# A change to a kernel

A Trainium2 kernel in raw Bass. Each change is traced through the code before it is run; then its result is given, and at the end why.

## The inputs

From the reference program:

~~~python
D_MODEL = 1024
BATCH = 1
SEQ = 256
DEPTH = 2
MIX_WIDTH = 2 * D_MODEL
RET_WIDTH = MIX_WIDTH // 4
SSD_WIDTH = MIX_WIDTH // 2
FOX_WIDTH = MIX_WIDTH // 4
RET_HEAD_DIM = 128
RET_HEADS = RET_WIDTH // RET_HEAD_DIM
SSD_HEAD_DIM = 64
SSD_HEADS = SSD_WIDTH // SSD_HEAD_DIM
SSD_GROUPS = 2
SSD_STATE = 128
CONV_K = 4
CONV_DIM = SSD_WIDTH + 2 * SSD_GROUPS * SSD_STATE
FOX_HEAD_DIM = 64
FOX_HEADS = FOX_WIDTH // FOX_HEAD_DIM
CHUNK = 128
Q_BLOCK = 128
ROPE_BASE = 10000.0
EPS = 1e-6
IN_SIZES = (RET_WIDTH, RET_WIDTH, RET_WIDTH, RET_WIDTH,
            CONV_DIM, SSD_HEADS, SSD_WIDTH,
            FOX_WIDTH, FOX_WIDTH, FOX_WIDTH, FOX_WIDTH,
            FOX_HEADS)
N_IN = sum(IN_SIZES)
IN_OFFSETS = tuple(int(v) for v in np.cumsum(IN_SIZES)[:-1])
GRID_W = 64
CTX_LEN = 256
CONV_DIM_2 = 512
CONV_K_2 = 31
MLSTM_HEADS = 4
MLSTM_DIM = 1024
MLSTM_HEAD_DIM = MLSTM_DIM // MLSTM_HEADS
MLSTM_CHUNK = 64
M_INIT = -1e30
ATTN_HEADS = 8
ATTN_KV_HEADS = 2
def setup_inputs(seed=0):
    out = dict(first_inputs(seed))
    for name, value in second_inputs(seed + 1).items():
        if name != "x":
            out[name + "_2"] = value
    return out
def setup_inputs(seed=0):
    import zlib
    import numpy as np
    out = dict(_drawn_inputs(seed))
    spreads = {}
    factors = {'norm_g': 5.324,
     'conv_b': 6.723,
     'd_skip': 9.439,
     'ssd_norm_g': 8.0,
     'b_forget': 3.666,
     'norm1_w_2': 7.552,
     'norm2_w_2': 6.51,
     'branch_gate_b_2': 8.0,
     'conv_dw_b_2': 8.0,
     'conv_ln_w_2': 8.0,
     'conv_ln_b_2': 8.0,
     'mlstm_norm_w_2': 8.0,
     'q_norm_w_2': 8.0,
     'k_norm_w_2': 8.0,
     'ffn_conv_b_2': 7.051}
    for name, (base, spread) in spreads.items():
        noise = np.random.default_rng([zlib.crc32(name.encode()), seed]).standard_normal(out[name].shape)
        drawn = base * np.exp(spread * noise) if base else spread * noise
        out[name] = jnp.asarray(drawn.astype(out[name].dtype))
    for name, factor in factors.items():
        out[name] = (out[name] * factor).astype(out[name].dtype)
    return out
~~~

## The kernel

This version passes the check below. Parts that the changes do not touch are left out, as marked.

~~~python
from contextlib import ExitStack
import numpy as np
import concourse.bass as bass
from concourse import mybir
F32 = mybir.dt.float32
F32R = mybir.dt.float32r
I32 = mybir.dt.int32
ALU = mybir.AluOpType
ACT = mybir.ActivationFunctionType
AX_X = mybir.AxisListType.X
P = 128
D = 1024
KT = D // P
SEQ = 256
# ... lines 15 to 26 left out
CONV_K, CONV_T = 4, 12
# ... lines 28 to 34 left out
TT = CTX + SEQ
# ... lines 36 to 54 left out
def shape_constants():
# ... lines 56 to 93 left out
    low = (p[:, None] <= p[None, :])
# ... lines 95 to 110 left out
def parameter_columns(a):
    cols = np.zeros((P, len(GROUPS), P), np.float32)
    for g, group in enumerate(GROUPS):
        l = int(group[-1]) if group != "p0" else 0
        at = 0
        for name, n in PARAM_ROWS[group]:
            name, _, part = name.partition(":")
# ... lines 118 to 141 left out
FOX_BANKS, WO_BANKS, FOXO_BANKS = (0, 1, 2), (3, 4, 5), (6, 7)
# ... lines 143 to 145 left out
def conditioning_slots():
    slots = {(blk, l): [("ada", blk, l, s) for s in range(12 * blk)] for blk in (1, 2) for l in range(DEPTH)}
    first = slots[1, 0][4:8] + slots[1, 0][0:4]
# ... lines 149 to 162 left out
    late = slots[2, 1]
# ... lines 164 to 166 left out
def conditioning_streams(slot):
    _, blk, l, s = slot
    return (0,) if blk == 1 else (1, 2) if l == 0 or s < 8 else (1,)
def weight_slots(w):
    def conditioning(slot):
        _, blk, l, s = slot
        a = w["w_ada_t"] if blk == 1 else w["ada_w_2_t"]
        return slot, [(2, 0, D, a[l, s * 256:(s + 1) * 256, :].rearrange("(k p) n -> p k n", p=P))]
    first, hosts = conditioning_slots()
# ... lines 176 to 182 left out
    for name, parts in main:
# ... lines 184 to 186 left out
def main_slots(w):
# ... lines 188 to 204 left out
        for part, off, n in (("fv", FV, 2), ("xbc", XBC, 6), ("rq", RQ, 2), ("rk", RK, 2), ("fq", FQ, 2), ("fk", FK, 2)):
            for s in range(n):
                yield whole((part, l, s), w["w_in"], l, off + s * 256)
        for part, s in SSD_GATES:
# ... lines 209 to 212 left out
    for l in range(DEPTH):
# ... lines 214 to 218 left out
        for part, off, n in (("mk", MK, 4), ("aq", AQ, 2), ("mq", MQ, 4), ("mv", MV, 4)):
# ... lines 220 to 227 left out
        for b, (name, nk) in enumerate((("w_conv_out_2", 4), ("w_attn_out_2", 4), ("w_mlstm_out_2", 8))):
            gate = (0, 2, 1)[b]
            for s in range(4):
                gates.append(whole(("bg", l, b, s), w["w_in_2"], l, BG + gate * D + s * 256))
                outs.append((("bo", l, b, s), head_rows(l, s)) if b == 1 else whole(("bo", l, b, s), w[name], l, s * 256, nk=nk))
# ... lines 233 to 236 left out
            yield whole(("wo", 2, l, s, 0), w["w_out_2"], l, s * 256)
        for s in range(11):
            yield whole(("upa", l, s), w["ffn_w_up_2"], l, s * 256)
            yield whole(("upg", l, s), w["ffn_w_up_2"], l, D_FF + s * 256)
        for s in range(4):
# ... lines 242 to 247 stand in the diff
def split_part(name):
    if name[0] in ("rq", "rk", "xbc", "fq", "fk", "z", "rg", "fg"):
        return "one", name[1]
    if name[0] in ("cug", "cua", "mk", "aq", "mq"):
        return "mix", name[1]
# ... lines 253 to 260 left out
    if name[0] == "bo":
# ... lines 262 to 267 left out
RING, RING_OPEN = 5, 3
# ... lines 269 to 271 left out
def ring_places(names):
    kept = {name: l for l in range(DEPTH) for name in kept_slots(l)}
    order, last = list(range(RING)), [None] * RING
    places, prior, ahead_of_kept = [], [], {}
# ... lines 276 to 283 left out
        last[r] = name
# ... lines 285 to 295 left out
    def step(self, *names):
        self.n += 1
        for name in names:
            self.found[name] = (self.key, self.n)
        return self.sems[self.key], 1
    def wait_ge(self, sem, value):
        if self.seen.get(id(sem), 0) < value:
            self.eng.wait_ge(sem, value)
            self.seen[id(sem)] = value
def program(nc, w, out, known):
# ... lines 306 to 308 left out
    with ctx:
        def sb(name, shape, dt=F32):
            return ctx.enter_context(nc.sbuf_tensor(name, shape, dt))
        ps = ctx.enter_context(nc.psum_tensor("ps", [P, 8, 512], F32))
        xcT = sb("xcT", [P, KT, TT])
        def under(shape, at=0):
            with ExitStack() as inner:
                if at:
                    inner.enter_context(nc.sbuf_tensor(f"ahead_{len(laid)}_{at}", [P, at], F32))
                return inner.enter_context(nc.sbuf_tensor(f"parts_{len(laid)}_{at}", shape, F32R))
        LINE, ASIDE = 128, 48
        laid = [0]
        one_high, one_low = under([P, KT, SEQ], KT * SEQ + ASIDE), under([P, KT, SEQ], ASIDE)
        laid.append(1)
        h_low, h_low_late = under([P, KT, TT]), under([P, KT, TT], ASIDE)
# ... lines 324 to 329 left out
        w_high = sb("w_high", [P, SPLIT_BUFS, KT, P], F32R)
# ... lines 331 to 335 left out
        mk_high = under([P, 2, TT])
# ... lines 337 to 343 left out
        def small(name, parts):
            at, n = SMALL[name]
            return smalls[0:parts, at:at + n]
        dskip = small("dskip", P).rearrange("p (l t) -> p l t", l=DEPTH)
        rbias, nega = small("rbias", ROWS), small("nega", ROWS)
        mgb = small("mgb", ROWS).rearrange("p (l g) -> p l g", l=DEPTH)
        N_ARENA = 27040
        MIXED_AT, ROW_PARTS_AT = 15152 + LINE, 23088 + LINE
# ... lines 352 to 357 stand in the diff
        mixed_low = under([P, 16, SEQ], MIXED_AT)
        row_parts = under([P, CAUSAL], ROW_PARTS_AT)[0:ROWS, :]
        ssd_highs = under([P, 4, SEQ], V1_AT), under([P, 4, SEQ], RETP_AT)
        att_high, att_low = under([P, 4, TT], EM_AT), under([P, 4, TT], AQ_AT)
        mh_high, mh_low = (under([P, 4, TT]), under([P, 4, TT], MO_AT)), under([P, KT, TT], MQ_AT)
        mq_highs = under([P, 2, TT], MO_AT + 512), under([P, 2, TT], EM_AT + 512)
        mq_high = mq_highs[0:1] + 3 * mq_highs[1:2]
        mq_low, mk_low = mh_low, under([P, KT, TT], MK_AT)
        h_high = {"one": one_high, "mix": under([P, KT, TT], MV_AT), "gate": under([P, KT, TT], PB_AT), "up": under([P, KT, TT], FREE_AT)}
        BACK = CTX - ASIDE
        h_high_late = {"mix": under([P, KT, TT], MV_AT + ASIDE), "gate": under([P, KT, TT], PB_AT - BACK), "up": under([P, KT, TT], FREE_AT - BACK)}
        FREE_HIGH, ODD_PADS, ODD_COLUMNS, EVEN_PADS, EVEN_COLUMNS = 23680, 13440, 17536, 11264, 15488
        down_high = [[high[:, k, :] for at, n in ((FREE_HIGH, 6), (ODD_PADS, 4), (ODD_COLUMNS, 4), (EVEN_PADS, 4), (EVEN_COLUMNS, 4))
                      for high in [under([P, n, TT], at + aside)] for k in range(n)] for aside in (0, ASIDE)]
        att_high_late = under([P, 4, TT], EM_AT - BACK)
        mh_high_late = under([P, 4, TT], ASIDE), under([P, 4, TT], MO_AT - BACK)
        laid.append(1)
        merged_high, merged_low = (under([P, 4, TT], CACC_AT), under([P, 4, TT], AQ_AT)), under([P, KT, TT], MK_AT)
        a_parts = under([P, 2, TT])[0:ROWS, :, :]
# ... lines 377 to 382 stand in the diff
        class Carve:
            def __init__(self, at=0):
                self.at = at
            def __call__(self, *shape, parts=P):
                n = int(np.prod(shape))
                a = arena[0:parts, self.at:self.at + n]
# ... lines 389 to 453 left out
        def high_parts_of(phase, l):
            return h_high_late[phase] if l and phase in h_high_late else h_high[phase]
# ... lines 456 to 538 left out
        half_no = {half: n for n, half in enumerate(split_halves)}
# ... lines 540 to 552 left out
        def half_high(n):
            nk, columns = half_size(n)
            if columns == 2 * P:
                return w_high[:, n % SPLIT_BUFS, :, :].rearrange("p a b -> p (a b)").rearrange("p (k n) -> p k n", n=columns)
            return w_high[:, n % SPLIT_BUFS, 0:nk, 0:columns]
        def half_low(n):
            (name, j), (nk, columns) = split_halves[n], half_size(n)
            place = ring_low[:, place_of[slot_of[name]], :].rearrange("p (k n) -> p k n", k=KT)
            if columns == 2 * P:
                return place[:, j * nk:(j + 1) * nk, :]
            return place[:, 0:nk, j * P:j * P + columns]
# ... lines 564 to 568 left out
        def when(name):
            if known is None:
                return sems["pe"], 0
            key, value = known[name]
            return sems[key], value
        @block.sync
        def _(sync):
# ... lines 576 to 582 left out
            def load_slot(n):
                name, parts = slots[n]
                if prior_of[n] is not None and prior_of[n][0] == "kept":
                    kept_l = prior_of[n][1]
                    sp.wait_ge(*when(("h_high", "gate", kept_l, KT - 1)))
                    sp.wait_ge(*when(("used", ("bg", kept_l, 0, GATES_WHOLE - 1))))
                elif prior_of[n] is not None:
                    sp.wait_ge(*when(("used", prior_of[n])))
                for nk, c0, nn, src, *place in parts:
                    k0, p0, p1 = (place + [0, 0, P][len(place):])[0:3]
# ... lines 593 to 624 left out
        def _(tensor):
# ... lines 626 to 629 left out
            def unit(name, banks=None):
                banks = banks or rotation[0]
                b = banks[turn_of.get(banks, 0) % len(banks)]
                turn_of[banks] = turn_of.get(banks, 0) + 1
                if bank_owner[b] is not None:
                    pe.wait_ge(*when(("read", bank_owner[b])))
                bank_owner[b] = name
                units[name] = b
                return ps[:, b, :]
            def take(name):
                pe.wait_ge(*when(("slot", name)))
                return slot_view(name)
            def mm(o, a, b, first=True, last=True):
                return tensor.matmul(o, a, b, start=first, stop=last)
            def strip(o, wt, j, rhs, nk=KT, first=True, last=True, k0=0):
                for k in range(nk):
# ... lines 646 to 657 stand in the diff
                strips_of[parts, k0] = strips_of.get((parts, k0), 0) + 1
                if steady:
# ... lines 660 to 666 stand in the diff
                    for k in range(nk):
                        pe.wait_ge(*when(("w_low", n)))
                        i = mm(o, half_low(n)[:, k, :], high_tile(k), False, last and k == nk - 1)
                    return i
                for tiles in (range(nk - late), range(nk - late, nk)):
# ... lines 672 to 678 stand in the diff
                        pe.wait_ge(*when(("w_low", n)))
                        mm(o, half_low(n)[:, k, :], high_tile(k), False, False)
                if ahead_of_last is not None:
                    ahead_of_last()
                for k in range(nk):
                    pe.wait_ge(*when(("h_low",) + parts + (k0 + k,)))
                    i = mm(o, half_high(n)[:, k, :], low[:, k0 + k, lo:end], False, last and k == nk - 1)
                return i
# ... lines 687 to 711 left out
            def first_layer(l):
# ... lines 713 to 718 left out
                pe.wait_ge(*when(("rms1", l)))
                group_spread(u, rms1[:, 0:SEQ // 4], SEQ).then_inc(*pe.step(("full", ("nb1", l))))
                def project_half(part, s, j, banks=None):
                    name = (part, l, s)
                    if j == 0:
# ... lines 724 to 730 stand in the diff
                    project_half(part, s, 1, banks)
                def project(part, n):
                    for s in range(n):
                        project_slot(part, s)
                def project_tok(part, n):
                    for s in range(n):
                        wt = take((part, l, s))
                        u = unit((part, l, s))
                        for b in range(2):
# ... lines 740 to 742 left out
                            if b:
                                i.then_inc(*pe.step(("used", (part, l, s)), ("full", (part, l, s))))
                def project_values(s, tiles):
# ... lines 746 to 754 left out
                    if tiles[-1] == KT - 1:
                        i.then_inc(*pe.step(("used", name), ("full", name)))
# ... lines 757 to 766 left out
                i.then_inc(*pe.step(("used", ("dtf", l)), ("full", ("dtf", l))))
# ... lines 768 to 843 left out
                def fox_scores(pair):
                    pe.wait_ge(*when(("fq", l, pair // 4)))
                    pe.wait_ge(*when(("fk", l, pair // 4)))
                    us = [unit(("foxs", l, pair + e), FOX_BANKS) for e in range(2)]
# ... lines 848 to 852 left out
                    for e in range(2):
# ... lines 854 to 856 left out
                        mm(us[e][:, P:CAUSAL], head, row_parts[:, 0:SEQ], False, True).then_inc(*pe.step(("full", ("foxs", l, h))))
# ... lines 858 to 863 left out
                    tensor.transpose(u[:, SEQ:CAUSAL], s[:, SEQ:CAUSAL], ident).then_inc(*pe.step(("full", ("foxt", l, h))))
                def fox_values(pair):
                    unit(("foxo", l, pair // 2), FOXO_BANKS)
                    pe.wait_ge(*when(("fv", l, pair // 4)))
                    us = [ps[e * 64:(e + 1) * 64, units[("foxo", l, pair // 2)], 0:SEQ] for e in range(2)]
# ... lines 869 to 894 left out
                def project_out(s, half, j):
# ... lines 896 to 901 left out
                    i.then_inc(*pe.step(("used_half", half_no[name, j]), *([("full", ("wo1", l, s, half)), ("used", name)] if j else [])))
# ... lines 903 to 947 left out
            def second_layer(l):
# ... lines 949 to 997 left out
                def project_strip(part, t, lo, branch=(), **ahead):
                    name = (part, l) + branch + (t // 2,)
                    take(name)
                    strip_name = (part, l) + branch + (t,)
                    u = unit(strip_name)
                    i = split_strip(u[:, lo:TT], name, t % 2, lo, **ahead)
                    i.then_inc(*pe.step(("full", strip_name), ("used", name), ("used_half", half_no[name, t % 2])))
                def project_slot(part, s, lo, branch=()):
                    for j in range(2):
                        project_strip(part, 2 * s + j, lo, branch)
# ... lines 1008 to 1010 left out
                def project_values(n, banks=tuple(range(8))):
# ... lines 1012 to 1018 left out
                    halves = [half_no[name, k // 4] for k in range(KT)]
                    for k in range(KT):
                        pe.wait_ge(*when(("h_high", "back", l, k)))
                        pe.wait_ge(*when(("w_high", halves[k])))
                        mm(o, h_keep[:, k, at:at + P], half_high(halves[k])[:, k % 4, :], k == 0, False)
                    for k in range(KT):
                        pe.wait_ge(*when(("h_low", "back", l, k)))
                        mm(o, low_parts_of("back", l)[:, k, at:at + P], half_high(halves[k])[:, k % 4, :], False, False)
                    for k in range(KT):
                        pe.wait_ge(*when(("w_low", halves[k])))
                        i = mm(o, h_keep[:, k, at:at + P], half_low(halves[k])[:, k % 4, :], False, k == KT - 1)
                    i.then_inc(*pe.step(("full", ("mv", l, s, b2)), ("used", name), ("used_half", halves[0]), ("used_half", halves[KT - 1])))
# ... lines 1031 to 1123 left out
                def project_mo(t):
# ... lines 1125 to 1129 left out
                    i.then_inc(*pe.step(("full", ("mo", l, t)), ("used", name), ("used_half", half_no[name, t % 2])))
                att_scores(0)
                for n in range(len(jobs)):
                    todo = quarters(n, len(jobs))
                    first = 1 if n else len(todo)
# ... lines 1135 to 1207 left out
                def branch_gate(n):
                    b, s = n // 4, n % 4
                    project_slot("bg", s, lo, (b,))
                branch_gate(0)
                branch_gate(1)
                for t in range(KT):
                    m_turn(t)
                u = unit(("lnq", l))
                for t in range(DW_T):
# ... lines 1217 to 1222 stand in the diff
                for b, (high, low, parts) in enumerate(((ln_tiles, ln_low, ("ln", l)), (att_tiles, att_low, ("att", l)), (mh_tiles, mh_low, ("mh", l)))):
                    for s in range(4):
                        if 4 * b + s == 0:
                            branch_gate(2)
                        elif 1 < 4 * b + s < 11:
# ... lines 1228 to 1233 stand in the diff
                            i.then_inc(*pe.step(("used_half", half_no[name, j]), ("full", ("bo", l, b, 2 * s + j)), ("used", name)))
                merged_tiles = [merged_highs[l][k // 4][:, k % 4, :] for k in range(KT)]
                for s in range(4):
                    name = ("wo", 2, l, s, 0)
                    take(name)
                    if s < 3 or lo:
                        for j in range(2):
                            u = unit(("wo2", l, 2 * s + j))
                            i = split_strip(u[:, lo:TT], name, j, lo, merged_low, high=merged_tiles)
                            i.then_inc(*pe.step(("used_half", half_no[name, j]), ("full", ("wo2", l, 2 * s + j)), ("used", name)))
                        continue
                    us = [[unit(x) for x in (("wo2", l, 2 * s + j, 0), ("wo2", l, 2 * s + j))] for j in range(2)]
                    for j in range(2):
                        i = split_strip(us[j][0][:, 0:CTX], name, j, 0, merged_low, end=CTX, high=merged_tiles)
                        i.then_inc(*pe.step(("full", ("wo2", l, 2 * s + j, 0))))
                    i = split_strip(us[0][1][:, 0:SEQ], name, 0, CTX, merged_low, high=merged_tiles, ahead_of_last=lambda: half_sums(l, 1, 0))
                    i.then_inc(*pe.step(("used_half", half_no[name, 0]), ("full", ("wo2", l, 2 * s))))
                    i = split_strip(us[1][1][:, 0:SEQ], name, 1, CTX, merged_low, high=merged_tiles, ahead_of_lows=lambda: half_spread(l, 1, 0))
                    i.then_inc(*pe.step(("used_half", half_no[name, 1]), ("full", ("wo2", l, 2 * s + 1)), ("used", name)))
                def first_up():
                    wt = take(("upa", l, 0))
                    us = [unit(("upa", l, j)) for j in range(2)]
                    for e in range(2):
                        c = slice(e * CTX, e * CTX + SEQ)
                        for j in range(2):
                            for k in range(KT):
# ... lines 1260 to 1264 left out
                                i = mm(us[j][:, c], wt[:, k, j * P:(j + 1) * P], normed(l, 1)[:, k, c], k == 0, k == KT - 1)
                            if e:
                                i.then_inc(*pe.step(("full", ("upa", l, j)), ("used", ("upa", l, 0))))
                if lo:
                    norm(1, lo)
# ... lines 1270 to 1276 stand in the diff
                            continue
                        wt = take((part, l, s))
                        norm_spread(1, lo)
                        for j in range(2):
                            u = unit((part, l, j))
# ... lines 1282 to 1284 left out
                            i.then_inc(*pe.step(("full", (part, l, j)), ("used", (part, l, s))))
                def last_down():
# ... lines 1287 to 1293 left out
                    for part in range(2):
                        name = ("down", l, 3, part)
                        take(name)
                        for j in range(2):
                            strip_half(part, j, 0)
                            i = strip_half(part, j, 1)
                            i.then_inc(*pe.step(("used_half", half_no[name, j]), *([("used", name)] if j else [])))
# ... lines 1301 to 1305 left out
                    i.then_inc(*pe.step(("used_half", half_no[name, 0]), ("full", names[0][1])))
                    i = strip_half(2, 1, 1, ahead_of_lows=lambda: half_spread(l + 1, 0, 0))
                    i.then_inc(*pe.step(("used_half", half_no[name, 1]), ("used", name), ("full", names[1][1])))
                for s in range(4):
# ... lines 1310 to 1312 left out
                    us = [unit(("down", l, 2 * s + j)) for j in range(2)]
# ... lines 1314 to 1329 left out
        def _(scalar):
# ... lines 1331 to 1336 left out
            def high_parts(phase, n):
                while split_next[0] <= min(n, last_half[phase]):
# ... lines 1339 to 1341 left out
                    if m >= SPLIT_BUFS:
                        a.wait_ge(*when(("used_half", m - SPLIT_BUFS)))
                    scalar.activation(half_high(m), half_raw(m), ACT.Copy).then_inc(*a.step(("w_high", m)))
# ... lines 1345 to 1347 left out
            def first_layer(l):
# ... lines 1349 to 1359 left out
                one = ("one", l)
# ... lines 1361 to 1369 left out
                for s in range(2):
# ... lines 1371 to 1373 left out
                    scalar.activation(v1[:, :, s * 256:(s + 1) * 256], bank(("rv", l, s)).rearrange("p (a b) -> p a b", a=2), ACT.Copy).then_inc(*a.step(("v1", l, s), read(("rv", l, s))))
# ... lines 1375 to 1389 left out
                for s in range(2):
                    high_parts(one, half_no[("xbc", l, 0), s])
                    a.wait_ge(*when(full(("fv", l, s))))
                    scalar.activation(fv[:, :, s * 256:(s + 1) * 256], bank(("fv", l, s)).rearrange("p (a b) -> p a b", a=2), ACT.Copy).then_inc(*a.step(("fv", l, s), read(("fv", l, s))))
# ... lines 1394 to 1396 left out
                        scalar.activation(xconv[:, t, :], xconv[:, t, :], ACT.Silu, bias=col(g1, "conv_b")[:, t:t + 1]).then_inc(*a.step(("xconv", l, t)))
                def swap_halves(part, i2, x):
                    key, x = f"swapped_{part}{i2}", x[:, 2 * i2:2 * i2 + 2, :].rearrange("p a b -> p (a b)")
                    a.wait_ge(*when(("raw" + part, l, i2)))
                    if l:
                        a.wait_ge(*when(("ssdv", l - 1, KT - 1)))
# ... lines 1403 to 1408 stand in the diff
                    a.wait_ge(*when(full(("xbc", l, s))))
                    if l:
                        a.wait_ge(*when(("foxv", l - 1, FOX_HEADS - 1)))
                        a.wait_ge(*when(("foxpT", l - 1, FOX_HEADS - 1)))
                        a.wait_ge(*when(("pads", l)))
                    scalar.activation(xpad[:, 2 * s:2 * s + 2, CONV_K - 1:], bank(("xbc", l, s)).rearrange("p (a b) -> p a b", a=2), ACT.Copy).then_inc(*a.step(("xpad", l, s), read(("xbc", l, s))))
                    convolved(*CONVOLVED.get(("xbc", s), ()))
                for part, dst, scale in (("rq", q1, 1.0), ("rk", k1, RET_DH ** -0.5)):
                    for s in range(2):
                        high_parts(one, half_no[(part, l, s), 1] + 2)
# ... lines 1419 to 1422 left out
                        scalar.activation(dst[:, 2 * s:2 * s + 2, :].rearrange("p a b -> p (a b)"), bank((part, l, s)), ACT.Copy, scale=scale).then_inc(*a.step(("raw" + part[1], l, s), read((part, l, s))))
                        swap_halves(part[1], s, dst)
                        convolved(*CONVOLVED.get((part, s), ()))
                for s in range(2):
                    high_parts(one, half_no[("fq", l, s), 1] + 2)
                    a.wait_ge(*when(full(("fq", l, s))))
                    scalar.activation(fqT[:, 2 * s:2 * s + 2, :], bank(("fq", l, s)).rearrange("p (a b) -> p a b", a=2), ACT.Copy, scale=FOX_DH ** -0.5).then_inc(*a.step(("fq", l, s), read(("fq", l, s))))
                convolved(*CONVOLVED["fq", 1])
                for s in range(2):
                    high_parts(one, half_no[("fk", l, s), 1] + 2)
                    a.wait_ge(*when(full(("fk", l, s))))
                    scalar.activation(fkT[:, 2 * s:2 * s + 2, :], bank(("fk", l, s)).rearrange("p (a b) -> p a b", a=2), ACT.Copy).then_inc(*a.step(("fk", l, s), read(("fk", l, s))))
                for b in range(2):
                    for half in range(2):
                        a.wait_ge(*when(full(("xst", l, b, half))))
                        a.wait_ge(*when(("roped", l, "k", 1)))
                        scalar.activation(xs_tok[:, b, half * 512:(half + 1) * 512], bank(("xst", l, b, half)), ACT.Copy).then_inc(*a.step(("xst", l, b, half), read(("xst", l, b, half))))
# ... lines 1440 to 1451 left out
                def u_done(t):
                    a.wait_ge(*when(("u", l, t)))
                    a.wait_ge(*when(("retv", l, RET_HEADS - 1)))
                    scalar.activation(mixed_high(t), mixed[:, t, :], ACT.Copy, scale=col(g1, "ssd_norm_g")[:, t:t + 1]).then_inc(*a.step(("h_high", "wo1", l, t)))
# ... lines 1456 to 1484 left out
                scalar.activation(last_gate, bank(("fg", l, 1)), ACT.Copy).then_inc(*a.step(("fg_raw", l), read(("fg", l, 1))))
                def mixed_highs(*tiles):
                    for t in tiles:
                        a.wait_ge(*when(("mixed", l, t)))
                        scalar.activation(mixed_high(t), mixed[:, t, :], ACT.Copy).then_inc(*a.step(("h_high", "wo1", l, t)))
                for h in range(FOX_HEADS):
# ... lines 1491 to 1495 left out
                    scalar.activation(fox_pT[:, h % 2, :], bank(("foxt", l, h))[:, 0:CAUSAL], ACT.Copy).then_inc(*a.step(("foxpT", l, h), read(("foxt", l, h))))
                    high_parts(mixing, half_no[("wo", 1, l, 0, 0), 0] + h + 2)
                    if h == 3:
                        a.wait_ge(*when(full(("ssdr", l))))
                        scalar.activation(rms1, bank(("ssdr", l))[:, 0:SEQ], ACT.Copy).then_inc(*a.step(("ssdr", l), read(("ssdr", l))))
# ... lines 1501 to 1550 left out
            def second_layer(l):
# ... lines 1552 to 1561 left out
                def half_norms(i2):
                    added = ("x2", l, 0) if i2 else ("x2", l - 1, 1)
                    load_root()
                    a.wait_ge(*when(("used", ("bg", l, 2, 3) if i2 else ("upg", l - 1, 10))))
# ... lines 1566 to 1576 left out
                def norm(i2, lo, streams):
# ... lines 1578 to 1585 left out
                    a.wait_ge(*when(("used", ("bg", l, 2, 3))))
# ... lines 1587 to 1597 left out
                scalar.activation(ak, bank(("ak", l)), ACT.Copy).then_inc(*a.step(("akraw", l), read(("ak", l))))
                a.wait_ge(*when(full(("av", l))))
                scalar.activation(av.rearrange("p a b -> p (a b)"), bank(("av", l)), ACT.Copy).then_inc(*a.step(("av", l), read(("av", l))))
# ... lines 1601 to 1604 left out
                scalar.activation(g_raw, bank(("mgraw", l)), ACT.Copy).then_inc(*a.step(("g_raw", l), read(("mgraw", l))))
# ... lines 1606 to 1613 left out
                def keys(t):
                    high_parts(mix, half_no[("mk", l, t // 2), t % 2] + 2)
                    a.wait_ge(*when(full(("mk", l, t))))
                    scalar.activation(mk[:, t, :], bank(("mk", l, t)), ACT.Copy, scale=M_DH ** -0.5).then_inc(*a.step(("mk", l, t), read(("mk", l, t))))
# ... lines 1618 to 1633 left out
                for t in range(4):
                    high_parts(mix, half_no[("aq", l, t // 2), t % 2] + 2)
                    a.wait_ge(*when(full(("aq", l, t))))
                    scalar.activation(aq[:, t, lo:TT], bank(("aq", l, t))[:, lo:TT], ACT.Copy).then_inc(*a.step(("aqraw", l, t), read(("aq", l, t))))
# ... lines 1638 to 1642 left out
                for t in range(KT):
                    high_parts(("back", l), half_no[("mq", l, t // 2), t % 2] + 2)
                    a.wait_ge(*when(full(("mq", l, t))))
                    scalar.activation(mq[:, t, lo:TT], bank(("mq", l, t))[:, lo:TT], ACT.Copy).then_inc(*a.step(("mq", l, t), read(("mq", l, t))))
# ... lines 1647 to 1651 left out
                    if t >= 4:
                        for name in ahead_of_kept[l]:
                            a.wait_ge(*when(("used", name)))
                        for k in range(2 * t - 8, 2 * t - 6):
                            a.wait_ge(*when(("h_high", "mix", l, k)))
                            scalar.activation(h_keep[:, k, :], high_parts_of("mix", l)[:, k, :].bitcast(F32), ACT.Copy).then_inc(*a.step(("h_high", "back", l, k)))
                high_parts(("back", l), half_no[("mv", l, 1), 0])
                def values(quarter):
                    s, b2, b = quarter // 4, quarter // 2 % 2, quarter % 2
                    if b:
                        a.wait_ge(*when(full(("mv", l, s, b2))))
                        scalar.activation(mv[:, 2 * b2:2 * b2 + 2, s, 0:M_DH], bank(("mv", l, s, b2)).rearrange("p (a b) -> p a b", a=2), ACT.Copy).then_inc(*a.step(("mv", l, s, b2), read(("mv", l, s, b2))))
# ... lines 1664 to 1679 left out
                def turned(n):
                    h, c0, nk = jobs[n]
                    for b in range(2):
# ... lines 1683 to 1685 left out
                        scalar.activation(att_pT[:, n % 4, 0:nk // P, b * P:(b + 1) * P], bank(("attt", l, n, b))[:, 0:nk].rearrange("p (a b) -> p a b", b=P), ACT.Copy).then_inc(*a.step(("attpT", l, n, b), read(("attt", l, n, b))))
                def score_highs(hd, tiles=range(2)):
                    if hd:
                        a.wait_ge(*when(full(("ms", l, hd - 1, 3))))
                    for k in tiles:
# ... lines 1691 to 1693 left out
                        scalar.activation(mk_high[:, k, :], mk[:, t, :], ACT.Copy).then_inc(*a.step())
                        scalar.activation(mq_high[hd][:, k, lo:TT], mq[:, t, lo:TT], ACT.Copy).then_inc(*a.step(("ms_high", l, t)))
                exps(0)
                for n in range(len(jobs)):
# ... lines 1698 to 1704 left out
                    first = 1 if n else len(todo)
# ... lines 1706 to 1740 left out
                for hd in range(M_HEADS):
                    for t in range(lo // P, 4):
                        scalar.activation(m_tok(hd, t), m_tok(hd, t), ACT.Copy, scale=m_sq[:, t, hd:hd + 1]).then_inc(*a.step(("mhs", l, hd)))
# ... lines 1744 to 1775 left out
                        o = upc[:, s % 2, 1, j, lo:TT]
                        scalar.activation(o, o, ACT.Silu).then_inc(*a.step(("ugs", l, t)))
                def down_highs(tiles, *free):
                    for ready in free:
                        a.wait_ge(*when(ready))
# ... lines 1781 to 1786 stand in the diff
                            t = 2 * s + j
                            if (name, s) != ("upa", 0):
                                if (name, s, j) == ("upg", 10, 1):
                                    down_highs(range(6, 8), ("ucg", l, 19))
                                high_parts(("up", l), half_no[(name, l, s), j] + 2)
                                if (name, s) == ("upg", 10):
# ... lines 1793 to 1798 left out
                            scalar.activation(o, bank((name, l, t))[:, lo:TT].rearrange("p (a b) -> p a b", b=SEQ), ACT.Copy).then_inc(*a.step(("upad", l, s, part, j), read((name, l, t))))
# ... lines 1800 to 1823 left out
        def _(gpsimd):
            p = Steps(gpsimd, "pool", sems, found)
            def back_lows(l):
                first = half_no[("mv", l, 0), 0]
                for n in range(first, last_half["back", l] + 1):
                    if l and split_halves[n][0][0] == "mo" and split_halves[n][1]:
                        continue
                    p.wait_ge(*when(("w_high", n)))
                    nk = half_size(n)[0] // 2
                    for part in (slice(0, nk), slice(nk, 2 * nk)):
                        gpsimd.tensor_tensor(half_low(n)[:, part, :], half_raw(n)[:, part, :], half_high(n)[:, part, :].bitcast(F32), ALU.subtract).then_inc(*p.step(("w_low", n)))
                    if n == first + 1:
                        p.wait_ge(*when(full(("mq", l, KT - 1))))
                        p.wait_ge(*when(("h_high", "back", l, KT - 1)))
# ... lines 1838 to 1841 left out
        def _(vector):
# ... lines 1843 to 1865 left out
            def ada_tile(slot, j):
                _, blk, l, s = slot
# ... lines 1868 to 1872 left out
                for stream in streams:
                    v.wait_ge(*when(("silu", stream)))
                    last = stream == streams[-1]
# ... lines 1876 to 1880 left out
                    vector.tensor_tensor_reduce(out=place if last else ada_dot[:, :], in0=place, in1=c_row[:, stream, :], scale=1.0, scalar=bias[:, t:t + 1], op0=ALU.mult, op1=ALU.add, accum_out=o).then_inc(*v.step(*([("mod", blk, l, t), ("used", slot)] if last else [dotted[-1]])))
# ... lines 1882 to 1884 left out
            def first_layer(l):
# ... lines 1886 to 1910 left out
                def weights_low(part, s, halves=(0, 1)):
                    for j in halves:
# ... lines 1913 to 1918 left out
                        v.wait_ge(*when(("w_high", n)))
                        vector.tensor_tensor(half_low(n), half_raw(n), half_high(n).bitcast(F32), ALU.subtract).then_inc(*v.step(("w_low", n)))
                for t in range(KT):
                    v.wait_ge(*when(("h1", l, t)))
                    vector.tensor_copy(one_high[:, t, :], h1[:, t, :]).then_inc(*v.step(("h_high", "one", l, t)))
# ... lines 1924 to 1960 left out
                for t in range(KT):
                    v.wait_ge(*when(("h_high", "one", l, t)))
                    vector.tensor_tensor(one_low[:, t, :], h1[:, t, :], one_high[:, t, :].bitcast(F32), ALU.subtract).then_inc(*v.step(("h_low", "one", l, t)))
# ... lines 1964 to 1990 left out
                def conv(t):
# ... lines 1992 to 1994 left out
                    for k in range(CONV_K):
                        wk = col(g1, "conv_w")[:, k * CONV_T + t:k * CONV_T + t + 1]
                        x = xpad[:, t, k:k + SEQ]
                        last = (("conv", l, t),) if k == CONV_K - 1 else ()
                        if k == 0:
                            vector.tensor_scalar(xconv[:, t, :], x, wk, None, ALU.mult, ALU.bypass).then_inc(*v.step(("cv", l, t, k)))
                        else:
                            v.wait_ge(*when(("cv", l, t, k - 1)))
                            vector.scalar_tensor_tensor(out=xconv[:, t, :], in0=x, scalar=wk, in1=xconv[:, t, :], op0=ALU.mult, op1=ALU.add).then_inc(*v.step(("cv", l, t, k), *last))
# ... lines 2004 to 2094 left out
                        vector.tensor_tensor(mixed_low[:, t, :], mixed[:, t, :], mixed_high(t).bitcast(F32), ALU.subtract).then_inc(*v.step(("h_low", "wo1", l, t)))
# ... lines 2096 to 2108 left out
                    vector.tensor_tensor(half_low(n), half_raw(n), half_high(n).bitcast(F32), ALU.subtract).then_inc(*v.step(("w_low", n)))
                    if dots_last:
                        ada_tiles(*split_halves[n])
                def add_out(s, half):
# ... lines 2113 to 2117 left out
                    for j in range(2):
                        t = 2 * s + j
                        u, x, gate = bank(("wo1", l, s, half))[:, j * SEQ:(j + 1) * SEQ], xT[:, t, :], mod1[:, l, 16 + t:17 + t]
                        last = [read(("wo1", l, s, half))] if j else []
# ... lines 2122 to 2221 left out
            def second_layer(l):
# ... lines 2223 to 2256 left out
                        vector.tensor_copy(high_parts_of(phase, l)[:, t, lo:TT], normed(l, phase == "up")[:, t, lo:TT]).then_inc(*v.step(("h_high", phase, l, t)))
# ... lines 2258 to 2261 left out
                        vector.tensor_tensor(low_parts_of(phase, l)[:, t, lo:TT], normed(l, phase == "up")[:, t, lo:TT], high_parts_of(phase, l)[:, t, lo:TT].bitcast(F32), ALU.subtract).then_inc(*v.step(*[("h_low", name, l, t) for name in ([phase, "back", "gate"] if phase == "mix" else [phase])]))
# ... lines 2263 to 2267 left out
                        vector.tensor_tensor(half_low(n), half_raw(n), half_high(n).bitcast(F32), ALU.subtract).then_inc(*v.step(("w_low", n)))
# ... lines 2269 to 2276 left out
                first = 1 if lo else 0
# ... lines 2278 to 2380 left out
                for i2 in range(2):
                    two = lambda x: x.rearrange("p (a b) -> p a b", a=1).to_broadcast([P, 2, SEQ])
                    x = aq[:, 2 * i2:2 * i2 + 2, CTX:TT]
                    rq = rotq[:, 2:4, :]
# ... lines 2385 to 2462 left out
                            vector.tensor_tensor(x, x, const("low" if d == 0 else "up"), ALU.mult).then_inc(*v.step(("mp", l, hd, d, s)))
# ... lines 2464 to 2531 left out
                        vector.tensor_copy(high[:, k, lo:TT], x[:, t, lo:TT]).then_inc(*v.step(("h_high", part, l, t)))
                        v.wait_ge(*when(("h_high", part, l, t)))
                        vector.tensor_tensor(low[:, t, lo:TT], x[:, t, lo:TT], high[:, k, lo:TT].bitcast(F32), ALU.subtract).then_inc(*v.step(("h_low", part, l, t)))
                for t in range(DW_T):
                    v.wait_ge(*when(("ln", l, t)))
                    vector.tensor_copy(mh_highs[l][0][:, t, lo:TT], cacc[:, t, lo:TT]).then_inc(*v.step(("h_high", "ln", l, t)))
                    v.wait_ge(*when(("h_high", "ln", l, t)))
                    vector.tensor_tensor(ln_low[:, t, lo:TT], cacc[:, t, lo:TT], mh_highs[l][0][:, t, lo:TT].bitcast(F32), ALU.subtract).then_inc(*v.step(("h_low", "ln", l, t)))
# ... lines 2540 to 2544 left out
                for b in range(3):
                    for t in range(KT):
# ... lines 2547 to 2575 left out
                        if b == 2:
                            high = merged_highs[l][t // 4][:, t % 4, lo:TT]
                            v.wait_ge(*when(("merged", l, t)))
                            vector.tensor_copy(high, o).then_inc(*v.step(("h_high", "wo2", l, t)))
                            v.wait_ge(*when(("h_high", "wo2", l, t)))
                            vector.tensor_tensor(merged_low[:, t, lo:TT], o, high.bitcast(F32), ALU.subtract).then_inc(*v.step(("h_low", "wo2", l, t)))
# ... lines 2582 to 2606 left out
                        vector.tensor_tensor(act_low[:, t, lo:TT], act[:, t, lo:TT], down_high[l][t][:, lo:TT].bitcast(F32), ALU.subtract).then_inc(*v.step(("h_low", "down", l, t)))
# ... lines 2608 to 2698 left out
    for _ in range(2):
# ... lines 2700 to 2705 left out
~~~

## The check

Each version is built for the chip and then run in the instruction-level simulator with its race detector on. The run must end, and the outputs must be finite and agree with the reference within bounds. A version can fail by a data race, a semaphore race, a deadlock, NaN or inf, wrong values, a read of memory that it has not written, or a refusal by the build. The simulator fills memory that was never written with NaN and refuses most reads of bytes that still belong to an earlier tile.

## Change 1, to the kernel above

~~~diff
--- before.py
+++ after.py
@@ -242,6 +242,8 @@
             for part, nk in enumerate((8, 8, 6)):
                 yield whole(("down", l, s, part), w["ffn_w_down_2"], l, s * 256, part * D, nk)
 SPLIT_BUFS = 4
+ONE_TWINNED = {("xbc", 0, 1), ("xbc", 1, 1), ("xbc", 3, 0), ("rq", 0, 0), ("fq", 0, 0)}
+UP_TWINNED = {("upa", s, 0) for s in range(1, 11, 2)}
 def first_tap_on_scalar(part, lo):
     return part == 1 or not lo
 GATES_WHOLE = 3
@@ -352,6 +354,7 @@
         V1_AT, RETP_AT = 4864 + ASIDE, 25344 + LINE + ASIDE
         CACC_AT, MQ_AT, MK_AT, AQ_AT, MO_AT, EM_AT = 2304, 4352, 8448, 16768, 18816, 24960
         MV_AT, PB_AT, FREE_AT = 12544, 20864, 19584
+        ONE_TWIN_AT = 15360
         laid.append(1)
         widths = (3 * D, D, DEPTH * 24, DEPTH * KT, DEPTH * 96, DEPTH * KT * 4, N_SMALL, 1, N_CONST, len(GROUPS) * P, 32)
         sb("before_arena", [P, -sum(n + -n % 8 for n in widths) % LINE])
@@ -377,6 +380,8 @@
         merged_high_late = under([P, 4, TT], CACC_AT - BACK), under([P, 4, TT], AQ_AT - BACK)
         ln_low = merged_high[0]
         att_highs, mh_highs, merged_highs = (att_high, att_high_late), (mh_high, mh_high_late), (merged_high, merged_high_late)
+        laid.append(1)
+        one_twin, up_twin = under([P, KT, SEQ], ONE_TWIN_AT), under([P, KT, TT])[:, :, 0:SEQ]
         laid.append(1)
         act_low = under([P, FT, TT])
         arena = sb("arena", [P, N_ARENA])
@@ -646,12 +651,17 @@
                     i = mm(o, wt[:, k, j * P:(j + 1) * P], rhs(k0 + k), first and k == 0, last and k == nk - 1)
                 return i
             strips_of, STEADY = {}, 4
-            def split_strip(o, name, j, lo, low=None, k0=0, first=True, last=True, end=TT, high=None, parts=None, ahead_of_lows=None, ahead_of_last=None, late=0):
+            def split_strip(o, name, j, lo, low=None, k0=0, first=True, last=True, end=TT, high=None, parts=None, ahead_of_lows=None, ahead_of_last=None, late=0, twin=None):
                 n = half_no[name, j]
                 nk = half_size(n)[0]
                 phase = split_part(name)
                 parts = parts or phase
                 low = low_parts_of(*phase) if low is None else low
+                def first_tile(k):
+                    if twin is None:
+                        return high_tile(k)
+                    pe.wait_ge(*when(("twin",) + parts + (k,)))
+                    return twin[:, k, :]
                 def high_tile(k):
                     return high_parts_of(*phase)[:, k0 + k, lo:end] if high is None else high[k][:, lo:end]
                 steady = strips_of.get((parts, k0), 0) >= STEADY and not late and ahead_of_lows is None and ahead_of_last is None
@@ -660,7 +670,7 @@
                     for k in range(nk):
                         pe.wait_ge(*when(("w_high", n)))
                         pe.wait_ge(*when(("h_high",) + parts + (k0 + k,)))
-                        mm(o, half_high(n)[:, k, :], high_tile(k), first and k == 0, False)
+                        mm(o, half_high(n)[:, k, :], first_tile(k), first and k == 0, False)
                     for k in range(nk):
                         pe.wait_ge(*when(("h_low",) + parts + (k0 + k,)))
                         mm(o, half_high(n)[:, k, :], low[:, k0 + k, lo:end], False, False)
@@ -672,7 +682,7 @@
                     for k in tiles:
                         pe.wait_ge(*when(("w_high", n)))
                         pe.wait_ge(*when(("h_high",) + parts + (k0 + k,)))
-                        mm(o, half_high(n)[:, k, :], high_tile(k), first and k == 0, False)
+                        mm(o, half_high(n)[:, k, :], first_tile(k), first and k == 0, False)
                     if ahead_of_lows is not None and len(tiles) == nk:
                         ahead_of_lows()
                     for k in tiles:
@@ -724,7 +734,7 @@
                         take(name)
                         unit(name, banks)
                     u = ps[:, units[name], j * SEQ:(j + 1) * SEQ]
-                    i = split_strip(u, name, j, 0, one_low, end=SEQ)
+                    i = split_strip(u, name, j, 0, one_low, end=SEQ, twin=one_twin if l and (part, s, j) in ONE_TWINNED else None)
                     i.then_inc(*pe.step(("used_half", half_no[name, j]), *([("used", name), ("full", name)] if j else [])))
                 def project_slot(part, s, banks=None):
                     project_half(part, s, 0, banks)
@@ -1217,6 +1227,24 @@
                     pe.wait_ge(*when(("lnsq", l, t)))
                     i = mm(u[:, lo:TT], ones.to_broadcast([P, P]), mv_sq[:, t, lo:TT], t == 0, t == DW_T - 1)
                 i.then_inc(*pe.step(("full", ("lnq", l))))
+                def paired_out(name, low, high, parts):
+                    _, _, b, s = name
+                    us, halves = [unit(("bo", l, b, 2 * s + j)) for j in range(2)], [half_no[name, j] for j in range(2)]
+                    for j in range(2):
+                        for k in range(4):
+                            pe.wait_ge(*when(("w_high", halves[j])))
+                            pe.wait_ge(*when(("h_high",) + parts + (k,)))
+                            mm(us[j][:, lo:TT], half_high(halves[j])[:, k, :], high[k][:, lo:TT], k == 0, False)
+                    for j in range(2):
+                        for k in range(4):
+                            pe.wait_ge(*when(("h_low",) + parts + (k,)))
+                            i = mm(us[j][:, lo:TT], half_high(halves[j])[:, k, :], low[:, k, lo:TT], False, False)
+                        i.then_inc(*pe.step(("used_half", halves[j])))
+                    for j in range(2):
+                        for k in range(4):
+                            pe.wait_ge(*when(("w_low", halves[j])))
+                            i = mm(us[j][:, lo:TT], half_low(halves[j])[:, k, :], high[k][:, lo:TT], False, k == 3)
+                        i.then_inc(*pe.step(("full", ("bo", l, b, 2 * s + j)), ("used", name)))
                 ln_tiles = [mh_highs[l][0][:, k, :] for k in range(4)]
                 att_tiles = [att_highs[l][:, k, :] for k in range(4)]
                 mh_tiles = [mh_highs[l][k // 4][:, k % 4, :] for k in range(KT)]
@@ -1228,6 +1256,9 @@
                             branch_gate(4 * b + s + 1)
                         name = ("bo", l, b, s)
                         take(name)
+                        if lo and b < 2:
+                            paired_out(name, low, high, parts)
+                            continue
                         for j in range(2):
                             u = unit(("bo", l, b, 2 * s + j))
                             i = split_strip(u[:, lo:TT], name, j, lo, low, high=high, parts=parts)
@@ -1270,7 +1301,8 @@
                 for s in range(11):
                     for part in ("upa", "upg"):
                         if (part, s) != ("upa", 0):
-                            project_slot(part, s, lo)
+                            for j in range(2):
+                                project_strip(part, 2 * s + j, lo, twin=up_twin if lo and (part, s, j) in UP_TWINNED else None)
                             continue
                         if not lo:
                             first_up()
@@ -1403,6 +1435,10 @@
                     scalar.dma_start(swapped[part][0:64, i2, :], x[64:P, :]).then_inc(sems[key], 16)
                     scalar.dma_start(swapped[part][64:P, i2, :], x[0:64, :]).then_inc(sems[key], 16)
                     found["swapped", l, part, i2] = (key, 32 * (l + 1))
+                if l:
+                    for t in range(KT):
+                        a.wait_ge(*when(("h_high", "one", l, t)))
+                        scalar.activation(one_twin[:, t, :], one_high[:, t, :].bitcast(F32), ACT.Copy).then_inc(*a.step(("twin", "one", l, t)))
                 a.wait_ge(*when("zeros"))
                 for s in range(6):
                     high_parts(one, half_no[("xbc", l, s), 1] + 2)
@@ -1781,6 +1817,10 @@
                     for t in tiles:
                         a.wait_ge(*when(("act", l, t)))
                         scalar.activation(down_high[l][t][:, lo:TT], act[:, t, lo:TT], ACT.Copy).then_inc(*a.step(("h_high", "down", l, t)))
+                if lo:
+                    for t in range(KT):
+                        a.wait_ge(*when(("h_high", "up", l, t)))
+                        scalar.activation(up_twin[:, t, :], high_parts_of("up", l)[:, t, lo:TT].bitcast(F32), ACT.Copy).then_inc(*a.step(("twin", "up", l, t)))
                 for s in range(11):
                     for part, name in enumerate(("upa", "upg")):
                         for j in range(2):
~~~

### Trace

1. The hunks in order.
 - Constants: `ONE_TWINNED` and `UP_TWINNED` name single halves.
 - `ONE_TWIN_AT = 15360`, an arena word offset.
 - `one_twin` is [P, 8, 256] F32R at 15360; `up_twin` is the first 256 columns of [P, 8, 512] F32R at 0.
 - `split_strip` gains `twin`, and `first_tile(k)` replaces `high_tile(k)` in the first pass of both variants.
 - `project_half` passes `one_twin` when l is 1.
 - `paired_out` is new: two PSUM units and two weight halves per "bo" slot, with steps `used_half`, `full` and `used`.
 - The "bo" loop calls it when `lo and b < 2`.
 - The up loop passes `up_twin`.
 - ScalarE gains two copy loops, stepping `("twin", "one", l, t)` and `("twin", "up", l, t)`.

2. Names of the new tensors. `under` names a tensor from `len(laid)` and `at`. A fresh `laid.append(1)` precedes the pair, and another precedes `act_low`. The pair differs in `at` (15360 and 0), and `act_low` at 0 has a larger `len(laid)`. No name repeats.

3. Bytes of `one_twin`. It covers words 15360 to 17408, inside `N_ARENA = 27040`. It overlaps `mixed_low` (from 15280, 4096 words), which is written after the twinned projections. `EVEN_COLUMNS` (15488) is read by the previous layer's down matmuls, which come before layer 1's `h_high one`. The carve of this layer's other tensors is left out, so no overlap with them shows.

4. Bytes of `up_twin`. Tile k covers words 512k to 512k+256. Does `act_low`, also at 0, overwrite it? The write is `act_low[:, t, lo:TT]`; with lo = 256, tile t covers 512t+256 to 512t+512. For t = 0 that is 256..512, and for t = 7 it is 3840..4096, against the twin's 3584..3840. They are disjoint. `merged_high_late` starts at 2304-208 = 2096; its tile 0 columns are 2352..2608, which meets twin tile 5 (2560..2816) by 48 words. Its readers are VectorE's subtraction into `merged_low`, whose `h_low` step the wo2 matmuls wait for, and the wo2 matmuls. `h_high up` follows the norm of their sum, so those reads are done before the twin write.

5. Twin values and legality. ScalarE reads an SBUF operand bitcast to F32 and writes F32R, in the form that already fills `h_keep`. The source is already rounded, so the copy keeps its value. Each element is written before the read: the copy waits on `("h_high", "one", l, t)` for t = 0..7, and the PE waits on `("twin",) + parts + (k,)`. The key is `("twin", "one", 1, k)` for xbc, rq and fq. For upa, `split_part` is partly left out; the ScalarE calls use `("up", l)`.

6. Could the ScalarE twin loops close a cycle? They wait on VectorE's `h_high` copies, which take normed tiles. The PE's first twinned use is xbc (0,1), and ScalarE's xbc evacuations come after the loop. For up, slot ("upa", 0) stays unsplit, and the first twinned strip is (upa, 1, 0), later than the copies. No printed line makes `h_high` depend on ScalarE work after the loop.

7. `paired_out` arithmetic, with halves n and n+1. Pass one runs four high by high matmuls per half, with `start` only at k = 0. Pass two adds high weight by low activation. Pass three adds low weight by high activation and stops at k = 3. The two units are different banks, so by the Trainium skill's PSUM page neither start clears the other's bits. The three products match `split_strip`.

8. `used` and `full` are stepped after pass three. `used` is recorded for j = 0 and then overwritten by j = 1, so `when(("used", name))` is the later value. The ring slot is held until the last `half_low` read. That suspicion closes.

9. `used_half` is stepped elsewhere: `i.then_inc(*pe.step(("used_half", halves[j])))` at the end of pass two. Its consumer is ScalarE: `if m >= SPLIT_BUFS: a.wait_ge(*when(("used_half", m - SPLIT_BUFS)))`, then `scalar.activation(half_high(m), ...)`. `half_high` indexes `n % SPLIT_BUFS`, so half n+4 rewrites the bytes of half n. The PE's own reads of `half_high(n)` end in pass two, so for the PE the release is in time.

10. Who else reads `half_high(n)`? VectorE does: `vector.tensor_tensor(half_low(n), half_raw(n), half_high(n).bitcast(F32), ALU.subtract).then_inc(*v.step(("w_low", n)))`. In the previous loop `used_half` came on the final matmul of `split_strip`. Both variants pass `pe.wait_ge(*when(("w_low", n)))` before that matmul, so `used_half` carried the end of VectorE's read as well. `project_values` does the same, its step following the `w_low` waits. In `paired_out` the wait `("w_low", halves[j])` stands in pass three, after the step.

11. Run with n = 40, 41. The PE waits for `w_high` 40 and 41, the `h_high` tiles and the `h_low` tiles, then increments for `used_half` 40. VectorE's subtraction for 40 waits only for `w_high` 40 and its place in VectorE's queue. ScalarE, at m = 44, buffer 0, sees `used_half` 40 and writes `w_high[:, 0]`. VectorE may not have started reading that buffer. On that order `half_low(40)` would be raw 40 minus rounded 44.

12. Does another wait order it? The `h_low` waits for ln tiles name VectorE work traced before the b loop, and the att ones are activation parts, not this subtraction. The branch gate before each "bo" slot waits on the `w_low` of its own halves, not of the following ones. Bank reuse waits on reads about eight units old. `high_parts` has three unprinted lines before the `if`, and ScalarE's gate evacuation and VectorE's loop at 2547 to 2575 are partly unprinted. A chain through a gate buffer could exist there, but none is printed, and the old code needed none.

13. Deadlock in `paired_out`: half n+1 needs `used_half` n-3, already stepped by an earlier strip, so pass one does not wait on its own slot's release. Both units are taken up front, two of the rotation. ScalarE's lookahead of three halves after a gate strip covers the next slot. No cycle follows from the printed lines.

14. Weighing: the twins hold on the printed lines. The fault is the early `used_half`, which frees a buffer that VectorE may still have to read. It would be met as unordered accesses to `w_high`, before any value check, in layer 1's "bo" slots for b = 0 and 1. What remains open is an order through lines left out. The forecast is a data race.

Verdict before the run: it fails with a data race (chance of passing: 27 in 100).

### Result

The version failed with a data race.

~~~text
RaceCondition: Single-core race (core 0)
WRITE(w_high) without proper synchronization with prior op READ(w_high) which is DVE instruction #2599, but this WRITE is only synchronized with DVE instructions through #2598.
Prior Instruction I-22612 : DVE TensorTensor wait:S[act_steps]>=1285 out=[dt.float32r@parts_3_0_set+2176:[[10240, 128], [256, 4], [1, 128]]] in=[dt.float32@ring_set+2176:[[10240, 128], [256, 4], [1, 128]], dt.float32@w_high_set+3072:[[4096, 128], [1, 512]]] op=AluOpType.subtract  update:S[dve_steps]++1
Current Instruction I-17790 : ACT Activation wait:S[pe_steps]>=789 out=[dt.float32r@w_high_set+3072:[[4096, 128], [1, 512]]] in=[dt.float32@ring_set+6272:[[10240, 128], [256, 4], [1, 128]], 0, 1, 0] func=ActivationFunctionType.Copy  update:S[act_steps]++1
~~~

## Trying a fix

Step 10 found it: offset 3072 is buffer 3, and +128 in both ring operands marks second halves, places 1 and 3. DVE #2599 is the subtraction; I-17790 rewrites its input at `pe_steps>=789`, likely the early `used_half`. The release must follow `w_low`; pass three already waits there.

~~~diff
--- before.py
+++ after.py
@@ -1239,10 +1239,11 @@
                         for k in range(4):
                             pe.wait_ge(*when(("h_low",) + parts + (k,)))
-                            i = mm(us[j][:, lo:TT], half_high(halves[j])[:, k, :], low[:, k, lo:TT], False, False)
-                        i.then_inc(*pe.step(("used_half", halves[j])))
+                            mm(us[j][:, lo:TT], half_high(halves[j])[:, k, :], low[:, k, lo:TT], False, False)
                     for j in range(2):
                         for k in range(4):
                             pe.wait_ge(*when(("w_low", halves[j])))
                             i = mm(us[j][:, lo:TT], half_low(halves[j])[:, k, :], high[k][:, lo:TT], False, k == 3)
+                            if k == 0:
+                                i.then_inc(*pe.step(("used_half", halves[j])))
                         i.then_inc(*pe.step(("full", ("bo", l, b, 2 * s + j)), ("used", name)))
                 ln_tiles = [mh_highs[l][0][:, k, :] for k in range(4)]
~~~

The first matmul of pass three follows the `w_low` wait and every PE read of that half, so its increment orders ScalarE's rewrite after both readers. The PE gains no wait, and each half still makes two steps. `used_half` comes later, but half n+1 needs only n-3, so no cycle shows. The copy into `up_twin` comes later in the layer, and unprinted users of those arena words remain the main risk. Chance of passing: 77 in 100.

The patched version passed the check.

The run confirms that `used_half` placed after the `w_low` wait orders the rewrite; the patched version was not run on a chip. It cures the fault, since the release now follows both readers. It gives up releasing a half within pass two, but still releases it before that half's `full`. A wait on ScalarE for the `w_low` of half `m - SPLIT_BUFS`, before its copy into `half_high(m)`, would order VectorE's read too; that was not run. The edits were tested only together.

## Why change 1 failed

A rewrite of a buffer must be ordered after every other engine's reads of it, through the release or through another wait. The rule comes from the code: `split_strip` met it, since its last matmul comes after the `w_low` waits, so its release covered VectorE's read as well. On a chip (not run) ScalarE could overwrite the half before VectorE reads it; the Trainium skill's architecture page calls unsynced access by independent engines a real hazard.

The trace in hindsight. The forecast was right, by the real cause: steps 9 to 11 decided it.

Step 12 is false in "The branch gate before each "bo" slot": the code calls one at index 0 and for `1 < 4 * b + s < 11`, so slots 1 and 11 have none. The finding does not rest on it. Step 3 is false in placing the `down` matmuls before layer 1's `h_high one`: `main_slots` yields the `down` slots in a later loop over the layers than the xbc and rq slots, and `last_down` leads straight on to `half_spread(l + 1, 0, 0)`, so those matmuls come after the twin's reads. The overlap is harmless in that order too.

Step 11's halves 40 and 41 were an example in buffers 0 and 1; the reported pair is in buffer 3.

Step 12's doubt about an unprinted order is settled for the reported pair: none exists. The bank rotation there, the tensor layout behind step 3 and ScalarE's lookahead in step 13 rested on left-out lines. The patched version keeps both twins and passed, so the check accepts them.

To carry over. When a change moves a buffer's release earlier, list every engine that reads the buffer and check that the next write is still ordered after each reader's completion, through the release or through a wait of the writer's own; here a `w_low` wait carried VectorE's read.
